# Streaming of the modulation-weight tiles for the VectorE dot products: buffer depth, placement, issue points and spread over the projections

A Trainium2 kernel in raw Bass, reviewed for correctness before it was run.

## The reference

~~~python
import math
import jax, jax.numpy as jnp
from jax import lax
import numpy as np
D_MODEL = 1024
BATCH = 1
SEQ = 512
DEPTH = 2
CTX_LEN = 256
GRID_W = 64
MIX_WIDTH = D_MODEL
GLA_HEADS = 4
GLA_DV = MIX_WIDTH // 2 // GLA_HEADS
GLA_DK = GLA_DV // 2
GLA_RANK = 16
GLA_TAU = 16.0
GLA_CHUNK = 64
GLA_K_W = GLA_HEADS * GLA_DK
GLA_V_W = GLA_HEADS * GLA_DV
FOURIER_GROUPS = 4
FOURIER_WIDTH = MIX_WIDTH // 4
CONV_GROUPS = 4
CONV_WIDTH = MIX_WIDTH - GLA_V_W - FOURIER_WIDTH
CONV_K = 3
FFN_HIDDEN = -(-8 * D_MODEL // (3 * 256)) * 256
RMS_EPS = 1e-6
N_MOD = 6
STATE_COLS = GLA_K_W + GLA_V_W + 2 * GLA_RANK
IN_COLS = STATE_COLS + GLA_K_W + GLA_V_W + FOURIER_WIDTH + 3 * CONV_WIDTH
STATE_SPLITS = [GLA_K_W, GLA_K_W + GLA_V_W, GLA_K_W + GLA_V_W + GLA_RANK]
MAIN_SPLITS = [
    STATE_COLS,
    STATE_COLS + GLA_K_W,
    STATE_COLS + GLA_K_W + GLA_V_W,
    STATE_COLS + GLA_K_W + GLA_V_W + FOURIER_WIDTH,
    STATE_COLS + GLA_K_W + GLA_V_W + FOURIER_WIDTH + CONV_WIDTH,
    STATE_COLS + GLA_K_W + GLA_V_W + FOURIER_WIDTH + 2 * CONV_WIDTH,
]
kernel_name = "hybrid_gla_fourier_conv_dit_block"
def rmsnorm(x, g):
    xf = x.astype(jnp.float32)
    y = xf * lax.rsqrt(jnp.mean(xf * xf, axis=-1, keepdims=True) + RMS_EPS)
    return (y * g.astype(jnp.float32)).astype(x.dtype)
def modulate(h, shift, scale):
    return h * (1 + scale) + shift
def flip(t):
    return jnp.flip(t, axis=1)
def grid_pos_embed(n_tokens, dim, dtype):
    rows = n_tokens // GRID_W
    row = jnp.repeat(jnp.arange(rows, dtype=jnp.float32), GRID_W)
    col = jnp.tile(jnp.arange(GRID_W, dtype=jnp.float32), rows)
    quarter = dim // 4
    freqs = 1.0 / (10000.0 ** (jnp.arange(quarter, dtype=jnp.float32) / quarter))
    def enc(p):
        ang = p[:, None] * freqs[None, :]
        return jnp.concatenate([jnp.sin(ang), jnp.cos(ang)], axis=-1)
    return jnp.concatenate([enc(row), enc(col)], axis=-1).astype(dtype)
def gla_chunked(q, k, v, logg, s0, with_output=True):
    f32 = jnp.float32
    b, l, h, dk = k.shape
    dv = v.shape[-1]
    n = l // GLA_CHUNK
    k = k.astype(f32).reshape(b, n, GLA_CHUNK, h, dk)
    v = v.astype(f32).reshape(b, n, GLA_CHUNK, h, dv)
    g = jnp.cumsum(logg.astype(f32).reshape(b, n, GLA_CHUNK, h, dk), axis=2)
    g_last = g[:, :, -1]
    k_upd = k * jnp.exp(g_last[:, :, None] - g)
    ds = jnp.einsum('bnjhd,bnjhv->nbhdv', k_upd, v)
    decay = jnp.moveaxis(jnp.exp(g_last), 1, 0)
    def step(s, inp):
        dec, d = inp
        return dec[..., None] * s + d, s
    s_final, s_start = lax.scan(step, s0.astype(f32), (decay, ds))
    if not with_output:
        return None, s_final
    q = q.astype(f32).reshape(b, n, GLA_CHUNK, h, dk)
    g_mid = g[:, :, GLA_CHUNK // 2 - 1][:, :, None]
    scores = jnp.einsum('bnihd,bnjhd->bnhij', q * jnp.exp(g - g_mid), k * jnp.exp(g_mid - g))
    mask = jnp.tril(jnp.ones((GLA_CHUNK, GLA_CHUNK), dtype=bool))
    scores = jnp.where(mask, scores, 0.0)
    o_intra = jnp.einsum('bnhij,bnjhv->bnihv', scores, v)
    o_inter = jnp.einsum('bnihd,nbhdv->bnihv', q * jnp.exp(g), s_start)
    return (o_intra + o_inter).reshape(b, l, h, dv), s_final
def gla_state_inputs(p_state, w_dec_f, b_dec_f, w_dec_b, b_dec_b):
    k, v, lr_f, lr_b = jnp.split(p_state, STATE_SPLITS, axis=-1)
    b, l = k.shape[:2]
    k = k.reshape(b, l, GLA_HEADS, GLA_DK)
    v = v.reshape(b, l, GLA_HEADS, GLA_DV)
    logg_f = jax.nn.log_sigmoid((lr_f @ w_dec_f + b_dec_f).astype(jnp.float32)) / GLA_TAU
    logg_b = jax.nn.log_sigmoid((lr_b @ w_dec_b + b_dec_b).astype(jnp.float32)) / GLA_TAU
    return (k, v, logg_f.reshape(b, l, GLA_HEADS, GLA_DK), logg_b.reshape(b, l, GLA_HEADS, GLA_DK))
def zero_state(b):
    return jnp.zeros((b, GLA_HEADS, GLA_DK, GLA_DV), jnp.float32)
def fourier_mix(u):
    b, l, w = u.shape
    uf = u.astype(jnp.float32).reshape(b, l, FOURIER_GROUPS, w // FOURIER_GROUPS)
    y = jnp.fft.fft2(uf, axes=(1, 3), norm="ortho").real
    return y.reshape(b, l, w).astype(u.dtype)
def short_conv(b_gate, c_gate, u, conv_w, conv_b):
    z = c_gate * u
    zp = jnp.pad(z, ((0, 0), (1, 1), (0, 0)))
    y = conv_w[0] * zp[:, :-2] + conv_w[1] * zp[:, 1:-1] + conv_w[2] * zp[:, 2:] + conv_b
    return b_gate * y
def context_states(h, w_in, w_dec_f, b_dec_f, w_dec_b, b_dec_b):
    p_state = h @ w_in[:, :STATE_COLS]
    k, v, gf, gb = gla_state_inputs(p_state, w_dec_f, b_dec_f, w_dec_b, b_dec_b)
    s0 = zero_state(h.shape[0])
    _, s_f = gla_chunked(None, k, v, gf, s0, with_output=False)
    _, s_b = gla_chunked(None, flip(k), flip(v), flip(gb), s0, with_output=False)
    return s_f, s_b
def token_mixer(h, w_in, w_dec_f, b_dec_f, w_dec_b, b_dec_b, gla_norm_w, conv_w, conv_b, w_out, s_f0, s_b0):
    b, l, _ = h.shape
    p = h @ w_in
    p_state, q, r, u_four, b_gate, c_gate, u_conv = jnp.split(p, MAIN_SPLITS, axis=-1)
    k, v, gf, gb = gla_state_inputs(p_state, w_dec_f, b_dec_f, w_dec_b, b_dec_b)
    q = q.reshape(b, l, GLA_HEADS, GLA_DK) * (GLA_DK ** -0.5)
    o_f, s_f = gla_chunked(q, k, v, gf, s_f0)
    o_b, s_b = gla_chunked(flip(q), flip(k), flip(v), flip(gb), s_b0)
    o = o_f + flip(o_b)
    o = o * lax.rsqrt(jnp.mean(o * o, axis=-1, keepdims=True) + RMS_EPS)
    o = o * gla_norm_w.astype(jnp.float32).reshape(GLA_HEADS, GLA_DV)
    y_gla = o.reshape(b, l, GLA_V_W).astype(h.dtype) * jax.nn.silu(r)
    y_four = fourier_mix(u_four)
    y_conv = short_conv(b_gate, c_gate, u_conv, conv_w, conv_b)
    y = jnp.concatenate([y_gla, y_four, y_conv], axis=-1) @ w_out
    return y, s_f, s_b
def ffn_sublayer(x, shift, scale, gate, g_pre, g_post, w_ffn_in, w_ffn_out):
    h = modulate(rmsnorm(x, g_pre), shift, scale)
    a, u = jnp.split(h @ w_ffn_in, 2, axis=-1)
    y = (jax.nn.silu(a) * u) @ w_ffn_out
    return x + gate * rmsnorm(y, g_post)
def setup_inputs(seed: int = 0) -> dict:
    key = jax.random.key(seed)
    ks = jax.random.split(key, 24)
    f32 = jnp.float32
    D = D_MODEL
    def nrm(k, shape, scale):
        return jax.random.normal(k, shape, f32) * scale
    def gain(k, shape):
        return 1.0 + 0.05 * jax.random.normal(k, shape, f32)
    return {
        "x": nrm(ks[0], (BATCH, SEQ, D), 1.0),
        "c": nrm(ks[1], (BATCH, D), 1.0),
        "ctx": nrm(ks[2], (BATCH, CTX_LEN, D), 1.0),
        "c_ctx": nrm(ks[3], (D,), 1.0),
        "w_mod": nrm(ks[4], (DEPTH, D, N_MOD * D), 0.5 * D ** -0.5),
        "b_mod": nrm(ks[5], (DEPTH, N_MOD * D), 0.02),
        "g_mix_pre": gain(ks[6], (DEPTH, D)),
        "g_mix_post": gain(ks[7], (DEPTH, D)),
        "g_ffn_pre": gain(ks[8], (DEPTH, D)),
        "g_ffn_post": gain(ks[9], (DEPTH, D)),
        "w_in": nrm(ks[10], (DEPTH, D, IN_COLS), D ** -0.5),
        "w_dec_f": nrm(ks[11], (DEPTH, GLA_RANK, GLA_K_W), GLA_RANK ** -0.5),
        "b_dec_f": nrm(ks[12], (DEPTH, GLA_K_W), 0.1),
        "w_dec_b": nrm(ks[13], (DEPTH, GLA_RANK, GLA_K_W), GLA_RANK ** -0.5),
        "b_dec_b": nrm(ks[14], (DEPTH, GLA_K_W), 0.1),
        "gla_norm_w": gain(ks[15], (DEPTH, GLA_V_W)),
        "conv_w": nrm(ks[16], (DEPTH, CONV_K, CONV_WIDTH), CONV_K ** -0.5),
        "conv_b": nrm(ks[17], (DEPTH, CONV_WIDTH), 0.02),
        "w_out": nrm(ks[18], (DEPTH, MIX_WIDTH, D), MIX_WIDTH ** -0.5),
        "w_ffn_in": nrm(ks[19], (DEPTH, D, 2 * FFN_HIDDEN), D ** -0.5),
        "w_ffn_out": nrm(ks[20], (DEPTH, FFN_HIDDEN, D), FFN_HIDDEN ** -0.5),
    }
def reference(x, c, ctx, c_ctx, w_mod, b_mod, g_mix_pre, g_mix_post, g_ffn_pre, g_ffn_post,
              w_in, w_dec_f, b_dec_f, w_dec_b, b_dec_b, gla_norm_w, conv_w, conv_b, w_out,
              w_ffn_in, w_ffn_out):
    n_lat = x.shape[1]
    x = x + grid_pos_embed(n_lat, x.shape[-1], x.dtype)[None]
    xc = ctx
    for i in range(DEPTH):
        last = i == DEPTH - 1
        mod_lat = jnp.split((jax.nn.silu(c) @ w_mod[i] + b_mod[i])[:, None, :], N_MOD, axis=-1)
        mod_ctx = jnp.split((jax.nn.silu(c_ctx) @ w_mod[i] + b_mod[i])[None, None, :], N_MOD, axis=-1)
        mix_w = (w_in[i], w_dec_f[i], b_dec_f[i], w_dec_b[i], b_dec_b[i], gla_norm_w[i], conv_w[i], conv_b[i], w_out[i])
        h_lat = modulate(rmsnorm(x, g_mix_pre[i]), mod_lat[0], mod_lat[1])
        h_ctx = modulate(rmsnorm(xc, g_mix_pre[i]), mod_ctx[0], mod_ctx[1])
        if last:
            s_f, s_b = context_states(h_ctx, w_in[i], w_dec_f[i], b_dec_f[i], w_dec_b[i], b_dec_b[i])
        else:
            s0 = zero_state(xc.shape[0])
            y_ctx, s_f, s_b = token_mixer(h_ctx, *mix_w, s0, s0)
            xc = xc + mod_ctx[2] * rmsnorm(y_ctx, g_mix_post[i])
            xc = ffn_sublayer(xc, mod_ctx[3], mod_ctx[4], mod_ctx[5], g_ffn_pre[i], g_ffn_post[i], w_ffn_in[i], w_ffn_out[i])
        y_lat, _, _ = token_mixer(h_lat, *mix_w, s_f, s_b)
        x = x + mod_lat[2] * rmsnorm(y_lat, g_mix_post[i])
        x = ffn_sublayer(x, mod_lat[3], mod_lat[4], mod_lat[5], g_ffn_pre[i], g_ffn_post[i], w_ffn_in[i], w_ffn_out[i])
    return x
_drawn_inputs = setup_inputs
def setup_inputs(seed=0):
    import zlib
    import numpy as np
    out = dict(_drawn_inputs(seed))
    spreads = {}
    factors = {'ctx': 2.79,
     'c_ctx': 4.06,
     'g_mix_post': 3.214,
     'g_ffn_post': 3.18,
     'b_dec_f': 4.914,
     'b_dec_b': 4.862,
     'gla_norm_w': 5.357,
     'conv_b': 8.0}
    for name, (base, spread) in spreads.items():
        noise = np.random.default_rng([zlib.crc32(name.encode()), seed]).standard_normal(out[name].shape)
        drawn = base * np.exp(spread * noise) if base else spread * noise
        out[name] = __import__('jax').numpy.asarray(drawn.astype(out[name].dtype))
    for name, factor in factors.items():
        out[name] = (out[name] * factor).astype(out[name].dtype)
    return out
~~~

## The kernel before

This version passed the check below.

Parts that the change does not touch are left out, as marked.

~~~python
import itertools
from contextlib import ExitStack
import numpy as np
import concourse.bass as bass
from concourse import mybir
from concourse.alu_op_type import AluOpType as ALU
F32 = mybir.dt.float32
F32R = mybir.dt.float32r
I32 = mybir.dt.int32
ACT = mybir.ActivationFunctionType
P = 128
DEPTH, D, SEQ, CTX = 2, 1024, 512, 256
TOK = SEQ + CTX
KT = D // P
TT_ALL, TT_LAT = TOK // P, SEQ // P
HEADS, DK, DV, RANK, CHUNK = 4, 64, 128, 16, 64
HID = 2816 // P
BLOCKS = (8, 8, 6)
EPS = 1e-6
LN_SET = "natural_log_exp_and_others"
KW, VW, FW = HEADS * DK, HEADS * DV, 256
C_LR = KW + VW
C_Q = C_LR + 2 * RANK
C_R = C_Q + KW
C_F = C_R + VW
C_B, C_C, C_U = C_F + FW, C_F + 2 * FW, C_F + 3 * FW
W_IN = ([("lr", 0, C_LR)] + [("k", j, j * P) for j in range(2)] + [("v", j, KW + j * P) for j in range(4)]
        + [("r", j, C_R + j * P) for j in range(4)] + [("q", j, C_Q + j * P) for j in range(2)]
        + [("f", j, C_F + j * P) for j in range(2)] + [("c", j, C_C + j * P) for j in range(2)]
        + [("u", j, C_U + j * P) for j in range(2)] + [("b", j, C_B + j * P) for j in range(2)])
STATE_NAMES = ("lr", "k", "v")
RAW, RING = 2, 4
STEPS = [(0, 4), (1, 5), (0, 5), (1, 4), (0, 0), (1, 3), (0, 1), (1, 2), (0, 2), (1, 1), (0, 3), (1, 0)]
GROUPS, MW = 3, 2048
DOTS = {0: dict([(x, 3) for x in range(4, 8)] + [(x, 2) for x in range(8, 18)]),
        1: dict([(x, 2) for x in range(4, 8)] + [(x, 1) for x in range(8, 16)])}
DOT_GROUPS = {0: (1, 2), 1: (1,)}
X_PIECES = 2
PB, PG, PCW, PCB, PGN, PCOLS = 0, 48, 80, 86, 88, 92
FAST = 4
HALF = TOK // 2
LOW_P, LOW_S = (0, 1, 2, 5, 6), (3, 4)
WHOLE = {0: (1, 1), 1: (1, 2), 6: (2, 2)}
READ_ACT, READ_DVE = (0, 3), (1, 2, 4, 5, 6)
def fast_pairs(b):
    first = sum(BLOCKS[:b])
    return range(max(first, FAST), first + BLOCKS[b])
def normal_pairs(L, b):
    first = sum(BLOCKS[:b])
    return range(first, min(first + BLOCKS[b], FAST) if L == 0 else first + BLOCKS[b])
def tiles_of(L):
    return (4, 5, 0, 1, 2, 3) if L == 0 else (0, 1, 2, 3)
def build_order():
    modk = lambda L, g, ks: order.extend(("modk", L, g, k) for k in ks)
    order = [("pos", 0)]
    order += [("sq", 0, 0, 0, k) for k in range(KT)] + [("rstd", 0, 0, 0)]
    modk(0, 0, range(KT // 2))
    order += [("sq", 0, 0, 1, k) for k in range(KT)] + [("rstd", 0, 0, 1)]
    modk(0, 0, range(KT // 2, KT))
    order += [("mturn", 0, 0)]
    order += [("nrm", 0, 0, s, k) for s in range(2) for k in range(KT)]
    order += [("head", -1, 1, j, s) for s in range(2) for j in range(2)]
    def tail(L, w):
        nxt = (L, 1) if w == 0 else (L + 1, 0)
        more = nxt[0] < DEPTH
        late = lambda m: order.append(("late", L, w, m))
        piece = lambda *ks: modk(1, w, () if w else ks)
        def steps(kind, s, ks):
            if kind == "res":
                order.extend(("res", L, w, s, k) for k in ks)
            elif more:
                order.extend((kind,) + nxt + (s, k) for k in ks)
        def take(m):
# ... lines 74 to 167 left out
    for L in range(DEPTH):
        z, t, s, d = list(range(TT_ALL)), list(range(6)), list(range(12)), list(range(12))
        m = [16 * g + i for g in DOT_GROUPS[L] for i in range(16)]
        for x, (name, j, _) in enumerate(W_IN):
# ... lines 172 to 177 left out
            if x >= 8:
                if s:
                    order.append(("suffix", L, s.pop(0)))
                if x >= 9 and d:
                    order.append(("dstate", L, d.pop(0)))
            for _ in range(DOTS[L].get(x, 0)):
                order.append(("dot", L, m.pop(0)))
            if x == max(DOTS[L]):
                order.extend(("mcoef", L, g) for g in DOT_GROUPS[L])
        while d:
# ... lines 188 to 223 left out
ORDER = build_order()
# ... lines 225 to 256 left out
FOUR_UNITS = ("N1", "N0", "G0", "G1")
FULL = ("z", "turn", "suffix", "dstate", "four", "gate", "score", "o", "msq", "mean")
class Plan:
    def __init__(self):
        self.n0, self.full, self.before, self.acc = {}, {}, {}, {}
        n, used, kinds, copies, acc = 0, dict.fromkeys(("A0", "A1", "N0", "N1", "G0", "G1"), 0), {}, {}, 0
        g = 0
        for e in ORDER:
# ... lines 265 to 328 left out
PLAN = Plan()
PIECES = [e for e in ORDER if e[0] == "modk"]
PIECE = {e: i for i, e in enumerate(PIECES)}
MTURN = {e: i + 1 for i, e in enumerate(x for x in ORDER if x[0] == "mturn")}
COEF = {e: i + 1 for i, e in enumerate(x for x in ORDER if x[0] in ("mturn", "mcoef"))}
TILES = [e for e in ORDER if e[0] == "dot"]
TILE = {e: i for i, e in enumerate(TILES)}
L0_TILES = sum(DOTS[0].values())
LOW_V = (0, 3, 5, 7)
SQ, NRM, RES = ({e: i + 1 for i, e in enumerate(x for x in ORDER if x[0] == kind)} for kind in ("sq", "nrm", "res"))
YN = {e: i + 1 for i, e in enumerate(x for x in ORDER if x[:4] == ("res", 1, 1, 1) and x[4] % 2)}
IN_PSUM = (("rstd", 0, 0, 0), ("mean", 0, 0, 0), ("mean", 0, 1, 0), ("mean", 1, 0, 0), ("mean", 1, 0, 1), ("mean", 1, 1, 0), ("mean", 1, 1, 1),
           ("rstd", 0, 1, 0), ("rstd", 1, 0, 0), ("rstd", 1, 1, 0))
RSTD = {e: i + 1 for i, e in enumerate(x for x in ORDER if x[0] in ("mean", "rstd"))}
LOWS = {e: i + 1 for own in (True, False)
        for i, e in enumerate(x for x in ORDER if x[0] == "nrm" and (x[4] in LOW_V) == own)}
def before_pre(e):
    return ("res",) + ((e[1], 0) if e[2] else (e[1] - 1, 1)) + e[3:]
HALF_SEQ, HALF_CTX = SEQ // 2 + 2, CTX // 2 + 2
def width(c):
    if c[0] == "dft":
        return 2 * HALF_SEQ if c[1] < 4 else 4 * HALF_CTX
    return c[4] * P if c[0] == "fout" else 1024
X_KEPT = (64, 160)
X_BACK = {(0, 0): 32, (0, 1): 64, (1, 0): 96}
CHUNKS = [c for e in ORDER for c in chunks_of(e)]
WIDTH = [width(c) for c in CHUNKS]
N_CHUNKS = PLAN.total
TWICE = {(0, 1): PLAN.n0[("ffn_out", 0, 2)], (1, 0): PLAN.n0[("wout", 1)], (1, 1): PLAN.n0[("ffn_out", 1, 2)]}
KEPT = {n + RING + j: (L, j) for (L, _), n in TWICE.items() for j in range(4)}
FIRST_FFN = PLAN.n0[("ffn_in", 0, 0, 0)]
def replaced(n):
    return n - 2 * RING if n - RING in KEPT else n - RING
def apart(p):
    return PIECES[p][:3] == ("modk", 1, 2) and 2 <= PIECES[p][3] < 6
def piece_before(p):
    if apart(p):
        return PLAN.n0[("wout", 1)] + KT
    if PIECES[p][:3] == ("modk", 1, 2) and PIECES[p][3] >= 6:
        return PLAN.n0[("wout", 1)] + KT
    if PIECES[p][1:3] == (1, 0) and PIECES[p][3] < 2:
        return PLAN.n0[("proj", 0, 19)] + RAW + RING - 1
    if PIECES[p][1:3] == (1, 2) and PIECES[p][3] < 2:
        return PLAN.n0[("proj", 1, 17)] + RAW + RING - 1
    if PIECES[p][1:] == (1, 0, 7):
        return PLAN.n0[("late", 0, 0, 0)] + 11
    return PLAN.n0[PIECES[p - 2]] + RAW + RING - 1
def tile_before(t):
    L = TILES[t][1]
    if t - (L0_TILES if L else 0) < 2:
        return PLAN.n0[("proj", 1, 0)] + RING if L else PLAN.n0[("proj", 0, 1)] + RAW + RING - 1
    return PLAN.n0[TILES[t - 2]] + RAW + RING - 1
def bass_hybrid_block(nc: bass.Bass, stream, pairs, modw, modv, vecs, xT, pos_row, pos_col, cols, wdec, masks, mats, wide, x_keep, out):
    with ExitStack() as ctx:
        def sb(name, shape, dt=F32, stack=None):
            return (stack or ctx).enter_context(nc.sbuf_tensor(name, shape, dt))
        def sem(name):
            return ctx.enter_context(nc.semaphore(name))
        first = ExitStack()
        with first:
            raw0 = sb("raw0", [P, KT - 2, MW], stack=first)
        h_hi = sb("h_hi", [P, KT, TOK], F32R)
        h_lo = sb("h_lo", [P, KT, TOK], F32R)
        raw = sb("raw", [P, RAW, 1024])
        ring_high, ring_low, pieces_t = ExitStack(), ExitStack(), ExitStack()
        with ring_high:
            w_hi = sb("w_hi", [P, RING, 1024], F32R, stack=ring_high)
        w_place = sb("w_place", [P, RING, 1024])
        with ring_low:
            w_lo = sb("w_lo", [P, RING, 1024], F32R, stack=ring_low)
        w_sum = sb("w_sum", [P, RING, 1024])
        par = sb("par", [P, DEPTH * PCOLS + 16])
        wd = sb("wd", [97, 512])
        mask = sb("mask", [P, 2, P], I32)
        mat = sb("mat", [P, 4 * P + 2 * P + 2])
        chan = sb("chan", [P, 2 * P])
        one_d = sb("one_d", [P, P])
        one_v = sb("one_v", [P, P])
        ident = sb("ident", [P, P])
        eps = sb("eps", [P, 1])
        mark = sb("mark", [P, 8])
        csil = sb("csil", [P, KT, 32])
        with pieces_t:
            t4_hi = sb("t4_hi", [P, 4, HALF], F32R, stack=pieces_t)
            t4_lo = sb("t4_lo", [P, 4, HALF], F32R, stack=pieces_t)
        kept_t = ExitStack()
        with kept_t:
            kept_m = sb("kept_m", [P, 4, 4, 256], F32R, stack=kept_t)
        mraw = sb("mraw", [P, 2, MW])
        mrow = sb("mrow", [P, 512])
        modT = sb("modT", [P, 48, 2])
# ... lines 420 to 459 left out
            posr = sb("posr", [P, 4, 8], stack=ffn)
            posc = sb("posc", [P, 4, 64], stack=ffn)
        ssq, sil = sqb[:, 1, :], sqb[:, 0, :]
        with mix:
            kT = sb("kT", [P, 2, TOK], stack=mix)
            qT = sb("qT", [P, 2, TOK], stack=mix)
            ktok = sb("ktok", [P, TT_ALL, KW], stack=mix)
            vtok = sb("vtok", [P, TT_ALL, VW], stack=mix)
            ls = sb("ls", [P, TT_ALL, 2 * KW], stack=mix)
            S = sb("S", [P, 2, 12, 2, DV], stack=mix)
            r_s = sb("r_s", [P, 4, TOK], stack=mix)
            early, late = ExitStack(), ExitStack()
            with early:
                lrT = sb("lrT", [97, TOK], stack=early)
                eu = sb("eu", [P, 2, KW], stack=early)
                vst = sb("vst", [P, 2, TOK], stack=early)
                zs = sb("zs", [P, 2, 2 * KW], stack=early)
                cgz = sb("cgz", [P, 2, TOK], stack=early)
                bg = sb("bg", [P, 2, TOK], stack=early)
            uF = vst
            fy = ktok[:, :, :].rearrange("p (c a) b -> p c (a b)", c=2)
            cv = zs[:, :, :].rearrange("p a b -> p (a b)")[:, 0:TOK]
            with late:
                E = sb("E", [P, 2, 3, 2, 2, P], stack=late)
                Pm = sb("Pm", [P, 2, 2, 2, 2, P], stack=late)
                osq = sb("osq", [P, 4 * P], stack=late)
                rb = sb("rb", [P, 2, 4, P], stack=late)
        def ps(name, n):
            return ctx.enter_context(nc.psum_tensor(name, [P, n], F32))
        A = [ps("A0", 1024), ps("A1", 1024)]
        N = ps("N", 1024)
        G = [ps("G0", 512), ps("G1", 512)]
        first_in = [sem(f"first_in{j}") for j in range(KT - 2)]
        apart_in = [sem(f"apart_in{j}") for j in range(4)]
        mod_in, mod_used = [sem(f"mod_in{j}") for j in range(2)], sem("mod_used")
        vec_in, vec_silu = sem("vec_in"), sem("vec_silu")
        tile_in, tile_used = [sem(f"tile_in{j}") for j in range(2)], sem("tile_used")
        raw_in = [sem(f"raw_in{j}") for j in range(RAW)]
        hi_done, lo_done, chunk_used = sem("hi_done"), sem("lo_done"), sem("chunk_used")
        free = {u: sem(f"free_{u}") for u in ("A0", "A1", "N0", "N1", "G0", "G1")}
        full = {k: sem(f"full_{k}") for k in FULL}
        one_in, ident_in = sem("one_in"), sem("ident_in")
        par_in, consts_in, x_in, ctx_in, wd_in = (
            sem("par_in"), sem("consts_in"), sem("x_in"), sem("ctx_in"), sem("wd_in"))
        x_kept, x_back, out_sent = sem("x_kept"), sem("x_back"), sem("out_sent")
        eps_set = sem("eps_set")
        csil_zero, csil_ready = sem("csil_zero"), sem("csil_ready")
        lr_ones = sem("lr_ones")
        zneg_ready, zln_ready, ku_ready = sem("zneg_ready"), sem("zln_ready"), sem("ku_ready")
        ab_hi, four_f, four_hi, four_lo = sem("ab_hi"), sem("four_f"), sem("four_hi"), sem("four_lo")
        conv_f, conv_hi, conv_ready = sem("conv_f"), sem("conv_hi"), sem("conv_ready")
        qk_ready, r_scaled = sem("qk_ready"), sem("r_scaled")
        osq_ready, orstd_ready, yg_ready, yhi_ready, ylo_ready = (
            sem("osq_ready"), sem("orstd_ready"), sem("yg_ready"), sem("yhi_ready"), sem("ylo_ready"))
        ssq_ready, rstd_ready, xnew_ready, sq_ready, sq_used = (
            sem("ssq_ready"), sem("rstd_ready"), sem("xnew_ready"), sem("sq_ready"), sem("sq_used"))
        haff_ready, hhi_ready = sem("haff_ready"), sem("hhi_ready")
        yn_ready, rstd_copied, half_done = sem("yn_ready"), sem("rstd_copied"), sem("half_done")
        hlo_ready_p, hlo_ready_v = sem("hlo_ready_p"), sem("hlo_ready_v")
        pair_in, sums_ready, f_hi, f_lo, f_used = (
            [sem(f"pair_in{j}") for j in range(2)], sem("sums_ready"), sem("f_hi"), sem("f_lo"), sem("f_used"))
        f_lo_v, f_got, f_sum, f_step = sem("f_lo_v"), sem("f_got"), sem("f_sum"), sem("f_step")
        f_silu, f_gated = sem("f_silu"), sem("f_gated")
        t_sum, t_hi, t_lo, t1_moved, h_whole = sem("t_sum"), sem("t_hi"), sem("t_lo"), sem("t1_moved"), sem("h_whole")
        coef_step, mrow_ready, mod_turned = sem("coef_step"), sem("mrow_ready"), sem("mod_turned")
        ghi_ready, g_ready = sem("ghi_ready"), sem("g_ready")
        dve_step, act_step = sem("dve_step"), sem("act_step")
        def col(L, at, n=1):
            return par[:, L * PCOLS + at:L * PCOLS + at + n]
        def turn(L, tt):
            return tiles_of(L).index(tt) % 2
        def nth(L, tt):
            return 6 * L + tiles_of(L).index(tt)
# ... lines 533 to 547 left out
            if n in KEPT:
                return [t[:, k // 2, k % 2 * P:k % 2 * P + P] for t in chunk_at(n)]
            return [t[:, k * P:(k + 1) * P] for t in chunk_at(n)]
        def lo_wait(eng, n):
            eng.wait_ge(lo_done, n + 1)
        def read_out(eng, e):
            for u, before in PLAN.before[e]:
                eng.wait_ge(free[u], before + 1)
        def proj(L, name, j):
            return ("proj", L, [w[:2] for w in W_IN].index((name, j)))
        def h_wait(eng, L, w, s, k):
            e = ("nrm", L, w, s, k)
            eng.wait_ge(hlo_ready_v if k in LOW_V else hlo_ready_p, LOWS[e])
        def unit_of(e):
            u = PLAN.before[e][0][0]
            return G[int(u[1])][:, :] if u[0] == "G" else N[:, 512 * int(u[1]):512 * int(u[1]) + 512]
        def sum_bank(e):
            at = PLAN.before[e if e[0] == "mean" else ("sq",) + e[1:4] + (0,)][0][0]
            t0, t1, _ = span(e)
            return {"N0": N[:, 0:t1 - t0], "N1": N[:, 512:512 + t1 - t0], "G0": G[0][:, 0:t1 - t0],
                    "G1": G[1][:, 0:t1 - t0]}[at]
        def rstd_at(e):
            t0, t1, _ = span(e)
            return sum_bank(e) if e in IN_PSUM else rstd[:, t0:t1]
        def sq_at(e):
            s, k = e[3:]
            at = 256 * (1 + k // 2 % 2)
            return sqs[k % 2][:, at:at + CTX] if s else sqs[k % 2][:, 0:span(e)[1]]
        def scaled(e, j):
            t0, t1, _ = span(e)
            return ((N, G[1]) if e[3] else A)[j % 2][:, 0:t1 - t0]
        affine = {k: (N[:, 0:SEQ], A[1][:, 0:SEQ])[i % 2] for i, k in enumerate(LOW_V)}
        def affine_at(e):
            t0, t1, _ = span(e)
            return affine[e[4]][:, 0:t1 - t0] if ("rstd",) + e[1:4] in IN_PSUM and e[4] in LOW_V else y[:, e[4], t0:t1]
        def tile_at(t):
            return mraw[:, 0, 1024 * (t % 2):1024 * (t % 2) + 1024]
        def vec_at(v):
            return mraw[:, 1, 1024 * v:1024 * v + 1024]
        def piece_at(p):
            if apart(p):
                return piece_apart[PIECES[p][3] - 2]
            return raw0[:, p - 2, :] if 2 <= p < KT else mraw[:, p % 2, :]
        def piece_in(p):
            if apart(p):
                return apart_in[PIECES[p][3] - 2], 16
            if 2 <= p < KT:
                return first_in[p - 2], 16
            return mod_in[p % 2], 16 * (1 + sum(1 for q in range(p % 2, p, 2) if not apart(q) and not 2 <= q < KT))
        def o_at(b, h):
            pr, hp = divmod(h, 2)
            return A[b][:, hp * 512 + pr * P:hp * 512 + (pr + 1) * P]
        def o_all(b, mean):
            return A[b][:, :].rearrange("p (q m r) -> p q m r", q=2, m=2)[:, :, mean, :]
        def halves_of(L, ch):
            for t0, n, at in ((0, SEQ, 0), (SEQ, CTX, HALF_SEQ))[:1 if L else 2]:
                yield fy[:, ch, t0:t0 + n // 2 + 1], A[ch][:, at:at + n // 2 + 1]
                yield fy[:, ch, t0 + n - 1:t0 + n // 2:-1], A[ch][:, 512 + at + 1:512 + at + n // 2]
        def chunk_kind(n):
            return CHUNKS[n][0]
        def y_all(h, tt):
            return h[:, 0:4, tt * P:(tt + 1) * P].rearrange("p (r q) t -> p q r t", q=2)
        def quarter(t):
            return t.rearrange("p (k t) -> p k t", k=4)
        ring_f = lambda q, pos: f_weight(w_sum, q, pos)
        x_flat = x[:, :, :].rearrange("p a b -> p (a b)")
        m_flat = mraw[:, :, :].rearrange("p a b -> p (a b)")
        H4 = 4 * HALF
        T_hi, T_lo = {1: t1_hi, 2: t2_hi, 3: t3_hi, 4: t4_hi}, {1: t1_lo, 2: t2_lo, 3: t3_lo, 4: t4_lo}
        T_f = {1: quarter(t1_f[:, :, :].rearrange("p a b -> p (a b)")), 2: quarter(x_flat[:, H4:2 * H4]),
               3: quarter(x_flat[:, 3 * H4:4 * H4]), 4: quarter(m_flat[:, H4:2 * H4])}
        def y_block(k2, t2):
            return y[:, 4 * k2:4 * k2 + 4, HALF * t2:HALF * t2 + HALF]
# ... lines 621 to 639 left out
        BANKS = [N[:, 0:HALF], N[:, 512:512 + HALF], G[0][:, 0:HALF], G[1][:, 0:HALF],
                 A[0][:, 0:HALF], A[0][:, 512:512 + HALF], A[1][:, 0:HALF], A[1][:, 512:512 + HALF]]
        BANK_UNIT = ("N0", "N1", "G0", "G1", "A0", "A0", "A1", "A1")
# ... lines 643 to 661 left out
        def _(sp):
            sp.dma_start(par[:, :], cols).then_inc(par_in, 16)
            sp.dma_start(one_d[:, :], wide[:, 256:384]).then_inc(one_in, 16)
            def piece(p):
                if apart(p):
                    sp.wait_ge(ylo_ready, 6 + len(tiles_of(1)))
                elif p >= KT:
                    sp.wait_ge(tile_used, L0_TILES if PIECES[p][2] == 0 else len(TILES))
                    sp.wait_ge(mod_used, max(q for q in range(p) if q % 2 == p % 2 and not apart(q) and not 2 <= q < KT) + 1)
                sp.dma_start(piece_at(p), modw[p]).then_inc(piece_in(p)[0], 16)
            sp.dma_start(posr[:, :, :], pos_row).then_inc(x_in, 16)
            sp.dma_start(posc[:, :, :], pos_col).then_inc(x_in, 16)
            sp.dma_start(x[:, :, 0:SEQ], xT[:, :, 0:SEQ]).then_inc(x_in, 16)
            for p in range(KT):
                if p == X_PIECES:
                    sp.dma_start(x[:, :, SEQ:TOK], xT[:, :, SEQ:TOK]).then_inc(ctx_in, 16)
                    sp.dma_start(ident[:, :], wide[:, 512:640]).then_inc(ident_in, 16)
                piece(p)
            def pair_read(q):
                sp.wait_ge(f_lo, 5 * (q + 1))
                sp.wait_ge(sums_ready, 4 * (q + 1))
            def pair(q):
                if q > 1:
                    pair_read(q - 2)
                if q % 2 == 0:
                    for j in range(2):
                        sp.dma_start(raw[:, j, :], pairs[q, :, j, :]).then_inc(pair_in[0], 16)
                else:
                    if q == 1:
                        sp.wait_ge(mod_used, PIECE[("modk", 1, 0, KT - 1)] + 1)
                    sp.dma_start(m_flat[:, 2 * H4:2 * H4 + 1024], pairs[q, :, 0, :]).then_inc(pair_in[1], 16)
                    for j in (1, 2):
                        sp.dma_start(A_raw(q, 2, j), pairs[q, :, 1, 512 * (j - 1):512 * j]).then_inc(pair_in[1], 16)
            def tile(t):
                if t in (0, L0_TILES):
                    if t:
                        sp.wait_ge(chunk_used, TWICE[0, 1] + KT)
                    sp.wait_ge(mod_used, PIECE[("modk", 1 if t else 0, 0, KT - 1)] + 1)
                    nv = 1 if t else 2
                    sp.dma_start(mraw[:, 1, 0:1024 * nv], vecs[:, 0:1024 * nv].to_broadcast([P, 1024 * nv])).then_inc(vec_in, 16)
                if t > 1:
                    sp.wait_ge(tile_used, t - 1)
                sp.dma_start(tile_at(t), modv[t]).then_inc(tile_in[t % 2], 16)
            p, t = KT, 0
            for n in range(N_CHUNKS):
                while t < len(TILES) and tile_before(t) <= n:
                    tile(t)
                    t += 1
                while p < len(PIECES) and piece_before(p) <= n:
                    piece(p)
                    p += 1
                for b in range(len(BLOCKS)):
                    if n == n_out(b):
                        sp.wait_ge(lo_done, n)
                        for m in fast_pairs(b):
                            if m == fast_pairs(b)[1]:
                                sp.wait_ge(chunk_used, n)
                            pair(m - FAST)
                        pair_read(fast_pairs(b)[-2] - FAST)
                if n == FIRST_FFN + RING + 1:
                    sp.wait_ge(xnew_ready, KT + RES[("res", 0, 0, 1, KT - 1)])
                    for s in range(0, KT, 4):
                        sp.dma_start(x_keep[:, s:s + 4, :], x[:, s:s + 4, :]).then_inc(x_kept, 16)
                if n == RAW:
                    sp.wait_ge(xnew_ready, KT)
                    sp.wait_ge(ctx_in, 16)
                    for k in range(0, KT, 2):
                        sp.dma_start(x_keep[:, k:k + 2, :], x[:, k:k + 2, :]).then_inc(x_kept, 16)
                if n >= RAW:
                    sp.wait_ge(lo_done, n - RAW + 1)
                sp.dma_start(raw[:, n % RAW, 0:WIDTH[n]], stream[n, :, 0:WIDTH[n]]).then_inc(raw_in[n % RAW], 16)
                if n == RING - 1:
                    sp.dma_start(wd[:, :], wdec[:, 0, :]).then_inc(wd_in, 16)
                    for dst, src in ((mask, masks), (mat, mats), (chan, wide[:, 0:256]), (one_v, wide[:, 384:512])):
                        sp.dma_start(dst[:], src).then_inc(consts_in, 16)
        @block.gpsimd
        def _(pool):
            done = [0]
            pool.wait_ge(coef_step, 1)
            def low(n, i=None):
                at = n + 1
                pool.wait_ge(hi_done, at if i is None else 4 * i + at)
                hi, lo = chunk_at(n)
                pool.tensor_tensor(lo, like_chunk(n, raw[:, n % RAW, 0:WIDTH[n]]), hi.bitcast(F32),
                                   ALU.subtract).then_inc(lo_done, 1)
            def low_until(end):
# ... lines 748 to 759 left out
            for e in ORDER:
# ... lines 761 to 765 left out
                if e[0] == "fold":
                    low_until(PLAN.n0[("wout", e[1])])
                    T = tokens(e[1])
# ... lines 769 to 783 left out
                if e[0] == "nrm" and e[4] not in LOW_V:
                    low_until(PLAN.n0[e] + (RAW if PLAN.n0[e] == 0 else RING if e[1] else RING - 1))
                    k, (t0, t1, _) = e[4], span(e)
                    pool.wait_ge(hhi_ready, NRM[e])
# ... lines 788 to 791 left out
        def _(pe):
# ... lines 793 to 824 left out
            H = (h_hi, h_lo)
# ... lines 826 to 1093 left out
        def _(act):
# ... lines 1095 to 1099 left out
            def high(n, i=None, per=4, width=None):
                if n >= N_CHUNKS:
                    return
                r = 16 * (n // RAW + 1)
                act.wait_ge(raw_in[n % RAW], r if i is None else (16 * per // RAW) * i + r)
                width = width or (WIDTH[n] if i is None else 1024)
                src = raw[:, n % RAW, 0:width]
                if n in KEPT:
                    act.activation(chunk_at(n)[0], like_chunk(n, src), ACT.Copy).then_inc(hi_done, 1)
# ... lines 1109 to 1192 left out
            for e in ORDER:
# ... lines 1194 to 1202 left out
                elif e == ("mturn", 0, 0):
                    for j in range(RAW):
                        high(j)
                elif kind == "proj":
                    name, j, _ = W_IN[e[2]]
                    T = tokens(L, name)
                    if e[2] == 0:
                        act.wait_ge(x_kept, X_KEPT[L])
                    if e[2] == min(DOTS[L]):
                        vec = mraw[:, 1, 0:1024 if L else 2048]
                        act.wait_ge(vec_in, 16 * (L + 1))
                        act.activation(vec, vec, ACT.Silu).then_inc(vec_silu, 1)
                    if L == 0 and (name, j) == ("b", 0):
                        act.wait_ge(tile_used, L0_TILES)
                    if name == "u":
                        high(n0 + RING)
# ... lines 1219 to 1228 left out
                    dst = {"k": kT[:, j % 2, 0:T], "v": (vst if j < 2 else cgz)[:, j % 2, 0:T], "q": qT[:, j % 2, 0:T],
                           "f": uF[:, j % 2, 0:T], "c": cgz[:, j % 2, 0:T], "b": bg[:, j % 2, 0:T], "r": r_s[:, j, 0:T]}[name]
                    src = src[:, 0:T]
                    if e[2] > 1:
# ... lines 1233 to 1242 left out
                elif kind == "z":
                    q = TT_ALL * L + e[2]
                    b = e[2] % 2
                    act.wait_ge(zneg_ready, q + 1)
                    link(act.activation(zs[:, b, :], zs[:, b, :], ACT.Exp))
                    act.activation(zs[:, b, :], zs[:, b, :], ACT.Ln, bias=1.0).then_inc(zln_ready, 1)
                    if L == 0 and e[2] % 2:
                        high(n0 - 1 + RING)
# ... lines 1251 to 1268 left out
                elif kind == "dft":
                    if chunk_kind(n0 + RING) == "dft":
                        high(n0 + RING)
                    if e[2] == 0:
                        for j in range(2):
                            act.wait_ge(conv_f, 2 * L + j + 1)
                            act.activation(h_hi[:, 6 + j, 0:tokens(L)], bg[:, j, 0:tokens(L)], ACT.Copy).then_inc(conv_hi, 1)
                    if e[2] == (3 if L else 4):
                        act.wait_ge(chunk_used, n0 + 1)
# ... lines 1278 to 1442 left out
                elif e == ("head", -1, 1, 0, 0):
                    for j in range(RAW, RING):
                        high(j)
                elif kind == "keep":
# ... lines 1447 to 1460 left out
        def _(dve):
# ... lines 1462 to 1553 left out
                if not last:
                    sum_low(q + 1, 3)
                dve.wait_ge(f_used, at + 6)
                dve.tensor_tensor(sil[:, hi_half], sil[:, hi_half], bank(q, 5), ALU.add).then_inc(f_sum, 1)
                if not last:
                    weight_sum(q + 1, 5)
                    sum_low(q + 1, 4)
                dve.wait_ge(f_used, at + 7)
                dve.tensor_tensor(up[:, lo_half], part, bank(q, 6), ALU.add).then_inc(f_sum, 1)
                dve.wait_ge(f_silu, q + 1)
                dve.wait_ge(f_sum, summed(q, 6))
                dve.tensor_tensor(sil[:, 0:TOK], sil[:, 0:TOK], up, ALU.mult).then_inc(f_gated, 1)
                dve.wait_ge(ghi_ready, q + FAST + 1)
                dve.tensor_tensor(g_lo[:, gp:gp + 1, :], sqb[:, 0:1, :], g_hi[:, gp:gp + 1, :].bitcast(F32),
                                  ALU.subtract).then_inc(g_ready, 1)
            for e in ORDER:
                kind, L = e[0], e[1]
                n0 = PLAN.n0[e]
                if kind == "pos":
                    dve.wait_ge(x_in, 48)
                    for k in range(KT):
                        p = posr[:, k, :].rearrange("p (r c) -> p r c", c=1).to_broadcast([P, 8, 64]) if k < 4 else \
                            posc[:, k - 4:k - 3, :].to_broadcast([P, 8, 64])
                        xk = x[:, k, 0:SEQ].rearrange("p (r c) -> p r c", r=8)
                        dve.tensor_tensor(xk, xk, p, ALU.add).then_inc(xnew_ready, 1)
                elif kind == "mturn":
                    g = e[2]
                    dve.wait_ge(mod_turned, MTURN[e])
                    gather(L, g).then_inc(free["G0"], 1)
                    dve.wait_ge(free["G0"], PLAN.before[("modk", L, g, 0)][0][1] + 1)
                    coefficients(L, 16 * g, 16 * g + 16)
                    dve.wait_ge(coef_step, COEF[e])
                elif kind == "dot":
                    t, m = TILE[e], e[2]
                    if t in (0, L0_TILES):
                        dve.wait_ge(vec_silu, L + 1)
                    dve.wait_ge(tile_in[t % 2], 16 * (t // 2 + 1))
                    if L == 0:
                        if t:
                            dve.wait_ge(tile_used, t)
                        unused = bg[:, :, :].rearrange("p a b -> p (a b)")[:, 0:1024]
                        dve.scalar_tensor_tensor(unused, tile_at(t), 1.0, vec_at(0), ALU.mult, ALU.mult,
                                                 accum_out=modT[:, m, 0:1])
                    dve.scalar_tensor_tensor(tile_at(t), tile_at(t), 1.0, vec_at(1 - L), ALU.mult, ALU.mult,
                                             accum_out=modT[:, m, 1 - L:2 - L]).then_inc(tile_used, 1)
                elif kind == "mcoef":
                    a, b = 16 * e[2], 16 * e[2] + 16
                    dve.wait_ge(tile_used, TILE[("dot", L, b - 1)] + 1)
                    for v in range(2 - L):
                        bias = dve.tensor_tensor(modT[:, a:b, v], modT[:, a:b, v], col(L, PB + a, b - a), ALU.add)
                    link(bias)
                    coefficients(L, a, b)
                    dve.wait_ge(coef_step, COEF[e])
                elif kind == "proj":
                    name, j, _ = W_IN[e[2]]
                    T = tokens(L, name)
                    if e[2] == 0:
                        dve.wait_ge(x_kept, X_KEPT[L])
                        dve.memset(lrT[32:33, :], 1.0)
                        dve.memset(lrT[96:97, :], 1.0).then_inc(lr_ones, 1)
                        dve.memset(S[:, 0, 8, :, :], 0.0)
                        link(dve.memset(S[:, 1, 11, :, :], 0.0))
                    if name == "r":
                        read_out(dve, e)
                        dve.tensor_scalar(r_s[:, j, 0:T], r_s[:, j, 0:T], col(L, PGN + j), None, ALU.mult).then_inc(r_scaled, 1)
                    if name == "u":
                        read_out(dve, proj(L, "c", j))
                        dve.wait_ge(chunk_used, n0 + 1)
                        cu = by_bank(cgz[:, j, 0:T], T)
                        m = dve.tensor_tensor(cu, cu, out_banks(PLAN.acc[e], T), ALU.mult)
                        m.then_inc(free[f"A{PLAN.acc[e]}"], 1)
                    if name == "b":
                        read_out(dve, proj(L, "u", j))
                        for t0, t1, _ in segments(T):
                            tap = [col(L, PCW + 2 * w + j) for w in range(3)]
                            link(dve.tensor_scalar(cv[:, t0:t1], cgz[:, j, t0:t1], tap[1], col(L, PCB + j), ALU.mult, ALU.add))
                            link(dve.scalar_tensor_tensor(cv[:, t0 + 1:t1], cgz[:, j, t0:t1 - 1], tap[0], cv[:, t0 + 1:t1],
# ... lines 1631 to 1633 left out
                        read_out(dve, proj(L, "b", j))
                        dve.tensor_tensor(bg[:, j, 0:T], bg[:, j, 0:T], cv[:, 0:T], ALU.mult).then_inc(conv_f, 1)
                elif kind == "z":
                    tt = e[2]
                    b, q = tt % 2, TT_ALL * L + tt
                    dve.wait_ge(full["z"], PLAN.full[e])
                    link(dve.tensor_scalar(zs[:, b, :], unit_of(e), -1.0, None, ALU.mult))
                    dve.tensor_tensor(zs[:, b, :], zs[:, b, :], unit_of(e), ALU.min).then_inc(zneg_ready, 1)
                    dve.wait_ge(zln_ready, q + 1)
                    m = dve.scalar_tensor_tensor(ls[:, tt, :], unit_of(e), 0.0, zs[:, b, :], ALU.min, ALU.subtract)
                    m.then_inc(free[PLAN.before[e][0][0]], 1)
                elif kind == "suffix":
# ... lines 1646 to 1676 left out
                elif kind == "dft":
                    T = tokens(L)
                    if e[2] == 0:
                        for j in range(2):
                            dve.wait_ge(conv_hi, 2 * L + j + 1)
                            dve.tensor_tensor(h_lo[:, 6 + j, 0:T], bg[:, j, 0:T], h_hi[:, 6 + j, 0:T].bitcast(F32),
                                              ALU.subtract).then_inc(conv_ready, 1)
                elif kind == "halves":
# ... lines 1685 to 1943 left out
def dot_layout(a):
    return np.stack([a["w_mod"][L][:, m * P:(m + 1) * P].T for _, L, m in TILES])
def constants():
    t = np.arange(P)
# ... lines 1948 to 1963 left out
    row, c = np.repeat(np.arange(rows, dtype=np.float32), 64), np.tile(np.arange(64, dtype=np.float32), rows)
# ... lines 1965 to 1971 left out
def kernel(**inputs):
# ... lines 1973 to 1989 left out
    arrays = {
        "stream": stream_layout(a),
        "pairs": pair_layout(a),
        "modw": mod_layout(a),
        "modv": dot_layout(a),
        "vecs": _np.concatenate([a["c"][0], a["c_ctx"]])[None],
        "xT": _np.concatenate([feature_major(a["x"][0]), feature_major(a["ctx"][0])], 2),
# ... lines 1997 to 2006 left out
    args = [nc.dram_tensor(k, v.shape, _mybir.dt.from_np(v.dtype), kind="ExternalInput").ap() for k, v in arrays.items()]
    args.append(nc.dram_tensor("x_keep", (P, KT, TOK), F32, kind="Internal").ap())
    args.append(nc.dram_tensor("out_0_dram", (P, KT, SEQ), F32, kind="ExternalOutput").ap())
# ... lines 2010 to 2014 left out
~~~

## The change

Part of the modulation vector is computed on VectorE as dot products over 1024-wide weight tiles streamed by DMA alongside the input projections. The change deepens that stream from two buffers to three, so a tile can be in flight while two others wait or are in use. In layer 0 the third buffer is the idle `bg`, and the throw-away product moves from `bg` to `zs`; in layer 1 the third buffer is the half of `mraw` that the second vector no longer needs. The dots of layer 0 are spread more evenly, and tile loads are issued one chunk later relative to the tile they replace.

~~~diff
--- before.py
+++ after.py
@@ -31,10 +31,11 @@
 STATE_NAMES = ("lr", "k", "v")
 RAW, RING = 2, 4
 STEPS = [(0, 4), (1, 5), (0, 5), (1, 4), (0, 0), (1, 3), (0, 1), (1, 2), (0, 2), (1, 1), (0, 3), (1, 0)]
 GROUPS, MW = 3, 2048
-DOTS = {0: dict([(x, 3) for x in range(4, 8)] + [(x, 2) for x in range(8, 18)]),
+DOTS = {0: dict([(x, 3) for x in range(4, 6)] + [(x, 2) for x in range(6, 19)]),
         1: dict([(x, 2) for x in range(4, 8)] + [(x, 1) for x in range(8, 16)])}
+SLOTS = 3
 DOT_GROUPS = {0: (1, 2), 1: (1,)}
 X_PIECES = 2
 PB, PG, PCW, PCB, PGN, PCOLS = 0, 48, 80, 86, 88, 92
 FAST = 4
@@ -374,11 +375,11 @@
         return PLAN.n0[("late", 0, 0, 0)] + 11
     return PLAN.n0[PIECES[p - 2]] + RAW + RING - 1
 def tile_before(t):
     L = TILES[t][1]
-    if t - (L0_TILES if L else 0) < 2:
+    if t - (L0_TILES if L else 0) < SLOTS:
         return PLAN.n0[("proj", 1, 0)] + RING if L else PLAN.n0[("proj", 0, 1)] + RAW + RING - 1
-    return PLAN.n0[TILES[t - 2]] + RAW + RING - 1
+    return PLAN.n0[TILES[t - SLOTS]] + RAW + RING
 def bass_hybrid_block(nc: bass.Bass, stream, pairs, modw, modv, vecs, xT, pos_row, pos_col, cols, wdec, masks, mats, wide, x_keep, out):
     with ExitStack() as ctx:
         def sb(name, shape, dt=F32, stack=None):
             return (stack or ctx).enter_context(nc.sbuf_tensor(name, shape, dt))
@@ -492,9 +493,9 @@
         first_in = [sem(f"first_in{j}") for j in range(KT - 2)]
         apart_in = [sem(f"apart_in{j}") for j in range(4)]
         mod_in, mod_used = [sem(f"mod_in{j}") for j in range(2)], sem("mod_used")
         vec_in, vec_silu = sem("vec_in"), sem("vec_silu")
-        tile_in, tile_used = [sem(f"tile_in{j}") for j in range(2)], sem("tile_used")
+        tile_in, tile_used = [sem(f"tile_in{j}") for j in range(SLOTS)], sem("tile_used")
         raw_in = [sem(f"raw_in{j}") for j in range(RAW)]
         hi_done, lo_done, chunk_used = sem("hi_done"), sem("lo_done"), sem("chunk_used")
         free = {u: sem(f"free_{u}") for u in ("A0", "A1", "N0", "N1", "G0", "G1")}
         full = {k: sem(f"full_{k}") for k in FULL}
@@ -580,9 +581,11 @@
         def affine_at(e):
             t0, t1, _ = span(e)
             return affine[e[4]][:, 0:t1 - t0] if ("rstd",) + e[1:4] in IN_PSUM and e[4] in LOW_V else y[:, e[4], t0:t1]
         def tile_at(t):
-            return mraw[:, 0, 1024 * (t % 2):1024 * (t % 2) + 1024]
+            if t % SLOTS < 2:
+                return mraw[:, 0, 1024 * (t % SLOTS):1024 * (t % SLOTS) + 1024]
+            return bg[:, :, :].rearrange("p a b -> p (a b)")[:, 0:1024] if t < L0_TILES else mraw[:, 1, 1024:2048]
         def vec_at(v):
             return mraw[:, 1, 1024 * v:1024 * v + 1024]
         def piece_at(p):
             if apart(p):
@@ -698,11 +701,11 @@
                         sp.wait_ge(chunk_used, TWICE[0, 1] + KT)
                     sp.wait_ge(mod_used, PIECE[("modk", 1 if t else 0, 0, KT - 1)] + 1)
                     nv = 1 if t else 2
                     sp.dma_start(mraw[:, 1, 0:1024 * nv], vecs[:, 0:1024 * nv].to_broadcast([P, 1024 * nv])).then_inc(vec_in, 16)
-                if t > 1:
-                    sp.wait_ge(tile_used, t - 1)
-                sp.dma_start(tile_at(t), modv[t]).then_inc(tile_in[t % 2], 16)
+                if t >= SLOTS:
+                    sp.wait_ge(tile_used, t - SLOTS + 1)
+                sp.dma_start(tile_at(t), modv[t]).then_inc(tile_in[t % SLOTS], 16)
             p, t = KT, 0
             for n in range(N_CHUNKS):
                 while t < len(TILES) and tile_before(t) <= n:
                     tile(t)
@@ -1586,13 +1589,13 @@
                 elif kind == "dot":
                     t, m = TILE[e], e[2]
                     if t in (0, L0_TILES):
                         dve.wait_ge(vec_silu, L + 1)
-                    dve.wait_ge(tile_in[t % 2], 16 * (t // 2 + 1))
+                    dve.wait_ge(tile_in[t % SLOTS], 16 * (t // SLOTS + 1))
                     if L == 0:
                         if t:
                             dve.wait_ge(tile_used, t)
-                        unused = bg[:, :, :].rearrange("p a b -> p (a b)")[:, 0:1024]
+                        unused = zs[:, :, :].rearrange("p a b -> p (a b)")
                         dve.scalar_tensor_tensor(unused, tile_at(t), 1.0, vec_at(0), ALU.mult, ALU.mult,
                                                  accum_out=modT[:, m, 0:1])
                     dve.scalar_tensor_tensor(tile_at(t), tile_at(t), 1.0, vec_at(1 - L), ALU.mult, ALU.mult,
                                              accum_out=modT[:, m, 1 - L:2 - L]).then_inc(tile_used, 1)
~~~

## The check

The check is the build for the chip, then a run in the instruction-level simulator with its race detector on. The run must end, and the outputs must be finite and agree with the reference within bounds. The ways it can end:

A. it passes
B. a data race: two accesses to the same memory (SBUF, PSUM or DRAM) that nothing orders, a PSUM bank conflict among them
C. a semaphore race: a wait that different increments can meet, or an increment or clear that is not ordered with a wait and can change what the wait sees
D. deadlock or hang: instructions wait on each other for ever, whether the build finds the cycle, the simulator stops, or the run times out
E. NaN or inf turns up in an output or on the way
F. wrong values: finite, but they differ from the reference by more than the check allows
G. a read of memory that was never written or still holds another tile's data, or an access out of bounds
H. the build refuses the kernel: no space, an operand or instruction that the hardware rules do not allow, or a check of the builder such as low-precision accumulation
I. the chip stops the program with an error

## The review, before the run

**Counts.** `DOTS[0]` is now 2·3 + 13·2 = 32, the same as before, and layer 1 keeps 16. `tile_in[t % SLOTS]` with `16 * (t // SLOTS + 1)` counts correctly, because tile t is number t//3 on its semaphore. The global t carries across the layers: 32 goes to slot 2, 33 to slot 0 and 34 to slot 1. Only one DMA per semaphore is in flight, since SP waits `tile_used >= t - SLOTS + 1`, meaning tile t-3 is done. VectorE had already waited for that tile's DMA.

**`bg` as a slot in layer 0.** It holds tiles 2, 5, …, 29. The next writer is ScalarE in `("b", 0)`, x = 19, behind `act.wait_ge(tile_used, L0_TILES)`. The last dots are at x = 18, so this is closed.

**`zs` as scratch.**
- Each z trip on VectorE ends after `zln_ready`, so ScalarE has finished with the buffer.
- VectorE's own last read followed by the scratch write is a same-engine WAR. The accepted version already had that form: the second dot overwrites `tile_at(t)` in place after the first reads it.
- Scratch after scratch is covered by `dve.wait_ge(tile_used, t)`.
- `cv` also lives in `zs`, but is first written at x = 19. By then `mcoef` for group 2 has waited for `tile_used` 32.
- A z trip after a dot would be an unguarded WAW. The z order is hidden, but `high(n0 - 1 + RING)` on odd z points to two z per projection, early on. Dots start at x = 4 and come last in their iteration.
- The shape is 2·512 = 1024, which fits.

**`mraw[:, 1, 1024:2048]` in layer 1.** `nv` is 1, so the vector and its Silu use only columns 0..1023.
- The same words are `m_flat[3072:4096]`, the landing place of odd pairs. They probably also overlay the kept chunks, since `kept_t` closes before `mraw` is allocated.
- Tile 32 waits `chunk_used, TWICE[0, 1] + KT`. The last layer-0 `ffn_out` matmuls come after every use of the pair weights and kept chunks.
- Pieces of group 2 wait for `tile_used` 48.

**Deadlock.** With n0 = x+1 after projection x, tile t is issued at n = x(t-3)+7. SP gets there once chunks up to x(t-3)+4 are split, and ScalarE makes those at projection x(t-3).
- The tightest consumers, tiles 3 and 6 in layer 0 and 35 and 37 in layer 1 among them, sit one projection later, so SP always arrives.
- The end of layer 0 is tight. Tile 28 is at x = 17, so `tile_before(31)` = 18+6 = 24. `piece_before` of the first layer-1 piece is 19+5 = 24, and that piece waits for `tile_used` 32. Both fall on n = 24, but the tile loop runs before the piece loop.
- Reaching n = 24 needs chunk 21 split, which the `u` projection at x = 17 does. That is before ScalarE stalls at x = 19.
- In layer 1, tile 47 goes out at offset 19 and the next pieces at 22.

**Least trusted: the first DMA into `bg`.** Tile 2 now goes out at n = 6, whereas VectorE first wrote `bg` at x = 4 after waiting for `x_kept`. SP does not wait for `x_kept`. It has seen `xnew_ready`, `mod_used` 8 and `lo_done` 4.
- Those order it after the position add, the squares and nearly all of the first normalization, through ScalarE's `high(3)` in `head`.
- They do not order it after VectorE's last low part.
- The mix tensors share space with the FFN stack. The visible sizes suggest `x` and `y` are in that stack.
- `bg` is the last tensor of mix, at words 25344 to 26880. A conflict needs `x` or `y` to lie at the very end of the overlaid region. The hidden allocation lines leave this open, but `x` first and `posr`/`posc` last is more natural.

**Other.** SBUF allocation is unchanged, one semaphore is added to roughly a hundred, and dtypes and arithmetic are the same. `mcoef` moves with `max(DOTS[L])`, and its counts follow `ORDER`.

A 80%, B 10%, C 1%, D 5%, E 0.5%, F 1.5%, G 1%, H 0.5%, I 0.5%.

Forecast: A.

## The result

The version failed with a data race.

~~~text
RaceCondition: Single-core race (core 0)
WRITE(zs) without proper synchronization with prior op READ(zs) which is DVE instruction #64, but this WRITE is only synchronized with DVE instructions through #63.
Prior Instruction I-11955 : DVE TensorScalarPtr wait:S[zln_ready]>=6 out=[dt.float32@ls_set+2560:[[3072, 128], [1, 512]]] in=[dt.float32@G1_set:[[512, 128], [1, 512]], 0, dt.float32@zs_set+512:[[1024, 128], [1, 512]]] op0=AluOpType.min reverse0=False op1=AluOpType.subtract reverse1=False apply_transpose=False is_tensor_scalar_addr=False is_scalar_tensor_tensor=True is_tensor_tensor_scan=False negate_second_output=False  update:S[free_G1]++1
Current Instruction I-11958 : DVE TensorScalarPtr wait:S[tile_in0]>=16 out=[dt.float32@zs_set:[[1024, 128], [1, 1024]], dt.float32@modT_set+32:[[96, 128], [1, 1]]] in=[dt.float32@mraw_set:[[4096, 128], [1, 1024]], 1, dt.float32@mraw_set+2048:[[4096, 128], [1, 1024]]] op0=AluOpType.mult reverse0=False op1=AluOpType.mult reverse1=False apply_transpose=False is_tensor_scalar_addr=False is_scalar_tensor_tensor=True is_tensor_tensor_scan=False negate_second_output=False 
~~~

## The repair

A later version passed the same check. Against the failing version:

~~~diff
--- before.py
+++ after.py
@@ -1584,18 +1584,20 @@
                     dve.wait_ge(mod_turned, MTURN[e])
                     gather(L, g).then_inc(free["G0"], 1)
                     dve.wait_ge(free["G0"], PLAN.before[("modk", L, g, 0)][0][1] + 1)
                     coefficients(L, 16 * g, 16 * g + 16)
                     dve.wait_ge(coef_step, COEF[e])
                 elif kind == "dot":
                     t, m = TILE[e], e[2]
                     if t in (0, L0_TILES):
                         dve.wait_ge(vec_silu, L + 1)
+                    if t == 0:
+                        read_out(dve, ("z", 0, TT_ALL - 1))
                     dve.wait_ge(tile_in[t % SLOTS], 16 * (t // SLOTS + 1))
                     if L == 0:
                         if t:
                             dve.wait_ge(tile_used, t)
                         unused = zs[:, :, :].rearrange("p a b -> p (a b)")
                         dve.scalar_tensor_tensor(unused, tile_at(t), 1.0, vec_at(0), ALU.mult, ALU.mult,
                                                  accum_out=modT[:, m, 0:1])
                     dve.scalar_tensor_tensor(tile_at(t), tile_at(t), 1.0, vec_at(1 - L), ALU.mult, ALU.mult,
                                              accum_out=modT[:, m, 1 - L:2 - L]).then_inc(tile_used, 1)
~~~

## Why

**The two instructions.** The prior one waits `zln_ready` >= 6. The z code waits `dve.wait_ge(zln_ready, q + 1)` with `q = TT_ALL * L + tt`, so q is 5. That is z trip tt = 5 of layer 0, the last of six, with b = 1. Its `scalar_tensor_tensor` into `ls` reads `zs[:, 1, :]`, which the message prints as `zs_set+512` with 512 words.

The current one waits `tile_in0` >= 16 and accumulates into `modT_set+32`. `modT` has two words per m, so m = 16, the first m of group 1, which is the first group in `DOT_GROUPS[0]`, and the tile is t = 0. Its output is `zs_set`, 1024 words: the new line `unused = zs[:, :, :].rearrange("p a b -> p (a b)")`. Words 512 to 1023 are shared.

**Why it is ordered only through #63.** In a z trip VectorE negates into `zs`, takes the minimum in place (`.then_inc(zneg_ready, 1)`), waits for `zln_ready`, then reads `zs` into `ls`. ScalarE waits for `zneg_ready` before its Exp and Ln. VectorE's wait on `zln_ready` therefore proves that the minimum is complete, which fits #63. It proves nothing about the read that follows, #64.

That read raises only `m.then_inc(free[PLAN.before[e][0][0]], 1)`, here `free_G1`. Before its first write, dot 0 waits for `vec_silu` and `tile_in[0]`. By the message, neither carries the completion of #64.

Within the z loop the gap is harmless. The halves alternate with `b = tt % 2`, so trip tt overwrites the half read in trip tt-2, and the handshake of trip tt-1 lies between. Dot 0 writes both halves straight after trip 5, and the half of trip 5 has had no later handshake. The earlier version wrote its throw-away product into `bg` and passed.

**The repair.** `if t == 0:` with `read_out(dve, ("z", 0, TT_ALL - 1))` makes VectorE wait for `free[u]` >= `before + 1` for the bank of z trip 5. The message shows #64 raising `free_G1`, so this is the missing completion. It is a real wait, so it cures the ordering. It cannot block by itself, since VectorE raises that count earlier in its own program.

Once at t = 0 is enough. Trip 5 is the last z of the layer, later dots already have `dve.wait_ge(tile_used, t)`, and layer 1 writes no scratch (`if L == 0:`). The repair holds nothing else. It leaves `SLOTS`, the new `DOTS`, `tile_before`, the third slot in `bg` and the slot in `mraw` as they were, and that version passed. None of them caused this failure, and none hid a second fault that the check finds.

**Not settled.** The second dot overwrites `tile_at(t)` after the first has read it, with no wait between, and that passes. There, read and write cover the same words in the same pattern. Here the read starts at word 512 and the write at word 0. No run shows whether this difference is what the detector goes by.

## On a chip

Harm looks unlikely but is not excluded: the dot writes word 512 only after 512 other elements, while the prior read starts there, and an overrun would put wrong numbers into `ls` for token tile 5. The Trainium skill's "VectorE: DVE Perf Modes" page reports a same-engine read after write without a semaphore as stale on trn2, and says that a next op which is not held starts before the pipe has emptied. It gives no measurement of a write after a read, so this rests on the code and inference, not run.

## The review in hindsight

The review found the exact pair and then dismissed it: "VectorE's own last read followed by the scratch write is a same-engine WAR. The accepted version already had that form: the second dot overwrites `tile_at(t)` in place after the first reads it."

It took the precedent to cover this pair too. In the precedent the two accesses name the same 1024 words in the same order. Here a 512-word read of the second half meets a 1024-word write from the first half. That the accepted pair passed did not show that this one would.

The code gave warning. The scratch itself is guarded on one engine by `dve.wait_ge(tile_used, t)`, and the `coef_step` waits and `link` calls, whose helpers are not printed, look like guards of VectorE against itself too. The last z read raises `free[...]`, and no printed line before dot 0 waits for it. The bullet "Each z trip on VectorE ends after `zln_ready`, so ScalarE has finished with the buffer" closes the hazard against ScalarE only.

The 10% for B seems to rest on the first DMA into `bg`, which the review named least trusted. The repaired version leaves that as it was and passed. The counts of `tile_in` and the reasoning that there is no deadlock are consistent with that pass.

## What to carry to other kernels

When scratch output moves to another buffer, list the last readers of the new buffer, those on the same engine included, and find a wait that proves each complete. A handshake with another engine proves nothing about what this engine issues after the increment that starts it, such as the read that follows. In a double-buffered loop like this one the last trip's half has no later handshake within the loop, so check what orders a new user that takes both halves at once behind that trip's read. A same-engine overwrite that a check accepted is no proof that another write after a read is ordered.
